# A change to a kernel

A Trainium2 kernel in raw Bass. Each change is traced through the code before it is run; then its result is given, and at the end why.

## The inputs

From the reference program:

~~~python
D_MODEL = 1024
BATCH = 1
SEQ = 512
DEPTH = 1
N_META = 16
RWKV_HEAD_DIM = 64
RWKV_HEADS = D_MODEL // RWKV_HEAD_DIM
RWKV_WIDTH = RWKV_HEADS * RWKV_HEAD_DIM
DECAY_LORA = 64
AAA_LORA = 64
GATE_LORA = 160
RWKV_LN_EPS = 64e-5
DIFF_HEAD_DIM = 64
DIFF_HEADS = D_MODEL // (2 * DIFF_HEAD_DIM)
DIFF_V_DIM = 2 * DIFF_HEAD_DIM
DIFF_QK_WIDTH = 2 * DIFF_HEADS * DIFF_HEAD_DIM
DIFF_V_WIDTH = DIFF_HEADS * DIFF_V_DIM
ROPE_THETA = 500000.0
ROPE_DIM = DIFF_HEAD_DIM // 4
D_FF = 4 * D_MODEL
N_BRANCH = 2
Q_BLOCK = 128
NORM_EPS = 1e-5
SUBLN_EPS = 1e-5
RWKV_COLS = 3 * RWKV_WIDTH + DECAY_LORA + AAA_LORA + GATE_LORA
DIFF_COLS = 2 * DIFF_QK_WIDTH + DIFF_V_WIDTH
GATE_COLS = N_BRANCH * D_MODEL
N_IN = RWKV_COLS + DIFF_COLS + GATE_COLS
_first_inputs = first_inputs
_narrow_inputs = first_inputs
PLE_DIM = 256
N_HEADS = 8
HEAD_DIM = 64
N_KV_HEADS = 2
HEADS_PER_GROUP = N_HEADS // N_KV_HEADS
L_CMP = 32
D_STRIDE = 16
CMP_HIDDEN = 256
L_SLC = 64
N_SEL = 16
EPS = 1e-6
def setup_inputs(seed=0):
    out = dict(first_inputs(seed))
    for name, value in second_inputs(seed + 1).items():
        if name != "x":
            out[name + "_2"] = value
    for name, value in third_inputs(seed + 2).items():
        if name != "x":
            out[name + "_3"] = value
    return out
def setup_inputs(seed=0):
    import zlib
    import numpy as np
    out = dict(_drawn_inputs(seed))
    spreads = {}
    factors = {'g_norm_mlp_3': 2.698}
    for name, (base, spread) in spreads.items():
        noise = np.random.default_rng([zlib.crc32(name.encode()), seed]).standard_normal(out[name].shape)
        drawn = base * np.exp(spread * noise) if base else spread * noise
        out[name] = __import__('jax').numpy.asarray(drawn.astype(out[name].dtype))
    for name, factor in factors.items():
        out[name] = (out[name] * factor).astype(out[name].dtype)
    return out
~~~

## The kernel

This version passes the check below. Parts that the changes do not touch are left out, as marked.

~~~python
import math
from contextlib import ExitStack, contextmanager
import numpy as np
import concourse.bass as bass
from concourse import mybir
F32 = mybir.dt.float32
F32R = mybir.dt.float32r
ALU = mybir.AluOpType
ACT = mybir.ActivationFunctionType
AX_X = mybir.AxisListType.X
P = 128
BANK = 512
class Stage:
    def __init__(self, nc, memory):
        self.nc, self.memory, self.sems = nc, memory, []
    def sb(self, name, shape, dtype=F32):
        return self.memory.enter_context(self.nc.sbuf_tensor(f"{name}_{self.nc.next_id()}", shape, dtype))
    def ps(self, name, shape):
        return self.memory.enter_context(self.nc.psum_tensor(f"{name}_{self.nc.next_id()}", shape, F32))
    def sem(self, name):
        s = self.nc.alloc_semaphore(f"{name}_{self.nc.next_id()}")
        self.sems.append(s)
        return s
# ... lines 24 to 35 left out
    for _ in range(count):
# ... lines 37 to 41 left out
        N, KG, _, KP, _ = w.shape
# ... lines 43 to 50 left out
class Ahead:
    def __init__(self, nc, memory):
        self.loaded, self.times = nc.alloc_semaphore("ahead_loaded"), 0
        self.place = memory.enter_context(nc.sbuf_tensor("ahead", [P, 8, P], F32, side="right"))
# ... lines 55 to 65 left out
def chain(nc, ones, jobs, T, norm, pending=None, ring=4, side=None, loads=(), taps=None, restore=None, ahead=None,
          following=None):
    scale, sums, inner_rstd = norm
    NB = 6
    slabs = [(j, n, i) for j, job in enumerate(jobs) for n in range(job.N) for i in range(len(job.groups))]
    S, A = len(slabs), min(ring - 1, len(slabs))
# ... lines 72 to 437 left out
    def __init__(self, eng, sem, round_no=0, per_round=0):
        self.eng, self.sem, self.n, self.round_no, self.per_round = eng, sem, 0, round_no, per_round
# ... lines 440 to 454 left out
T1 = 528
T2 = 512
# ... lines 457 to 461 left out
def rwkv_project(nc, c, w, w_next, p_next, first, h, fac_scr, early, chunk_decay, bonus_scr, gate_scr):
# ... lines 463 to 465 left out
    with stage(nc) as s:
# ... lines 467 to 489 left out
        def place(n):
            if n >= 27:
                return p_next[:, n - 27, :]
            return low[:, n, 1:T1 + 1] if n < 3 else rkv[(n // 3 - 1) % 2][:, n % 3, 1:T1 + 1]
        def group(i):
            return range(3 * i + 3, min(3 * i + 6, NT))
        with nc.Block() as block:
# ... lines 497 to 596 left out
            def _(act):
# ... lines 598 to 606 left out
                def evict(n):
# ... lines 608 to 612 left out
                    copy(hv(place(n)), acc[n % 2][:, :, 0:H], ACT.Copy).then_inc(evicted, 1)
# ... lines 614 to 649 left out
            def _(dve):
# ... lines 651 to 658 left out
                for i in range(8):
                    vec, fac, bonus, p = vecs[i % 2], facs[i % 2], bonuses[i % 2], rkv[i % 2]
                    def shift(tile, mix, out):
                        src, prev = p[:, tile, 1:T1 + 1], p[:, tile, 0:T1]
# ... lines 663 to 699 left out
def rwkv_tiles(nc, c, y, fac_scr, early, chunk_decay):
# ... lines 701 to 706 left out
    with stage(nc) as s:
# ... lines 708 to 747 left out
        with nc.Block() as block:
# ... lines 749 to 758 left out
            def _(pe):
# ... lines 760 to 771 left out
                            mm = nc.tensor.transpose(ps[:, n * P:(n + 1) * P], f[:, q, TW + w * P:TW + (w + 1) * P], c["ident"][:])
# ... lines 773 to 830 left out
                def values(sl, h, b):
                    if sl == 0:
                        return tokms[b][h, 2, :]
                    e, w = (sl - 1) // W, (sl - 1) % W
                    return toks[b][h, w, 3, half(e)]
# ... lines 836 to 892 left out
                def outputs(i):
                    b = i % 2
                    if i < 7:
                        pe.wait_ge(u0_copied, 2 * (i + 1) + 2)
                    for p in range(2):
                        for w in range(W):
                            for e in range(2):
                                out = psB[p][half(e), w * RC:(w + 1) * RC]
                                mm_(out, toks[b][half(p), w, 3, half(e)], kps[b][half(p), slot(e, w), 1, :], start=True, stop=False)
                                mm = mm_(out, us[b][half(p), slot(e, w), :], bps[b][half(p), slot(e, w), 1, :], start=False, stop=True)
                        mm.then_inc(in_ready, 1)
# ... lines 904 to 945 left out
            def _(act):
# ... lines 947 to 973 left out
                def outputs(i):
                    act.wait_ge(sr_ready, i + 1)
                    if i > 0:
                        act.wait_ge(y_out, 2 * i)
                    copy(ysr[:], psY[:], ACT.Copy).then_inc(sr_copied, 1)
# ... lines 979 to 1014 left out
            def _(dve):
# ... lines 1016 to 1022 left out
                def masked(i, of, banks, ready, done):
                    for e in range(2):
                        dve.wait_ge(ready, 2 * i + e + 1)
                        TT(of[:, slot(e, 0):slot(e, W), :, :], banks[e][:].rearrange("p (w q t) -> p w q t", w=W, q=2),
                           c["causal_pair"][:, None, :, :].broadcast_to([P, W, 2, RC]), ALU.mult).then_inc(done, 1)
# ... lines 1028 to 1076 left out
                def outputs(i):
                    dve.wait_ge(sr_copied, i + 1)
                    yv = y[:, i, RM:T1].rearrange("p (w a t) -> p w a t", w=W, a=2)
                    for p in range(2):
                        dve.wait_ge(in_ready, 2 * i + p + 1)
                        TT(yv[:, :, p, :], psB[p][:, 0:W * RC].rearrange("p (w t) -> p w t", w=W),
                           ysr[:].rearrange("p (w a) t -> p w a t", a=2)[:, :, p, :], ALU.add).then_inc(y_out, 1)
# ... lines 1084 to 1116 left out
class HeadsNorm:
# ... lines 1118 to 1141 left out
    def fetch(self, act, i):
        late = slice(T1 - T2, T1)
# ... lines 1144 to 1149 left out
    def act(self, act, t):
# ... lines 1151 to 1159 left out
        elif t % 3 == 1:
            act.wait_ge(self.eps_ready, i + 1)
            self.nc.scalar.activation(self.var[:], self.var[:], ACT.Sqrt).then_inc(self.root_ready, 1)
    def dve(self, dve, t):
        TT, TS, STT = self.nc.vector.tensor_tensor, self.nc.vector.tensor_scalar, self.nc.vector.scalar_tensor_tensor
# ... lines 1165 to 1171 left out
        elif t % 3 == 1:
# ... lines 1173 to 1186 left out
def qkv(nc, w, x, dst, side):
    N, R, NB, H = len(dst), 3, 3, T1 // 2
# ... lines 1189 to 1192 left out
    with stage(nc) as s:
        wbuf = [s.sb("wbuf", [P, 8, P]) for _ in range(R)]
        whi, wlo = ([s.sb(n, [P, 8, P], F32R) for _ in range(R)] for n in ("whi", "wlo"))
        acc = [s.ps("acc", [P, 2, BANK]) for _ in range(NB)]
# ... lines 1197 to 1200 left out
        with nc.Block() as block:
            @block.sync
            def _(sp):
                for i, ks in enumerate(pieces):
# ... lines 1205 to 1210 left out
            def _(pe):
                side.pe_mean(pe, 0)
                for n in range(N):
# ... lines 1214 to 1217 left out
                    for k in range(8):
                        for i, ks in enumerate(pieces):
                            if n == 0 and k == ks.start:
                                pe.wait_ge(*((piece_lo, i + 1) if i < 3 else (lo_ready, 1)))
                        for h in range(2):
                            for q, (wt, xt) in enumerate(((whi, xhi), (whi, xlo), (wlo, xhi))):
# ... lines 1224 to 1229 left out
            def _(act):
# ... lines 1231 to 1236 left out
                for i, ks in enumerate(pieces):
# ... lines 1238 to 1250 left out
            def _(dve):
# ... lines 1252 to 1255 left out
                for i, ks in enumerate(pieces):
# ... lines 1257 to 1268 left out
class HeadNorm:
# ... lines 1270 to 1280 left out
    def act(self, act, s):
# ... lines 1282 to 1288 left out
        elif s < 12 and s % 3 == 2:
            act.wait_ge(self.mean_ready, h + 1)
            self.nc.scalar.activation(self.rstd[:], self.rstd[:], ACT.Sqrt).then_inc(self.root_ready, 1)
    def dve(self, dve, s):
# ... lines 1293 to 1298 left out
        elif 0 < s < 13 and s % 3 == 0:
# ... lines 1300 to 1307 left out
def diff_attention(nc, c, p, o, subln, busy, ahead, following):
    SCALE = 64 ** -0.5
    M = T1 - T2
    NJ = T2 // P
    NA = 8 * NJ
    LO = BANK - M
    FACTOR, EPS = 1 - LAMBDA_INIT, 1e-5
    with stage(nc) as s:
        lam_in = s.sb("lam_in", [64, 4])
        lam_prod = s.sb("lam_prod", [64, 2])
# ... lines 1318 to 1326 stand in the diff
        least, total = ([s.sb(n, [P, NA]) for _ in range(2)] for n in ("least", "total"))
        share, inv, squares, scale = (s.sb(n, [P, NA]) for n in ("share", "inv", "squares", "scale"))
        unscaled, junk = s.sb("unscaled", [P, NA, P]), s.sb("junk", [P, P])
        diag = [s.sb("diag", [P, P]) for _ in range(4)]
        ps_s = [s.ps("ps_s", [P, 2 * BANK]) for _ in range(2)]
        ps_t, ps_m, ps_o, ps_v = (s.ps(n, [P, BANK]) for n in ("ps_t", "ps_m", "ps_o", "ps_v"))
        loaded, lam_mult, lam_sum, lam_done, lam_ready = (s.sem(n) for n in ("loaded", "lam_mult", "lam_sum", "lam_done", "lam_ready"))
        swap_ready, sin_done, cos_done, rope_done, vt_ready, vt_copied = (
            s.sem(n) for n in ("swap_ready", "sin_done", "cos_done", "rope_done", "vt_ready", "vt_copied"))
# ... lines 1336 to 1359 stand in the diff
                sp.dma_start(lam_in[:], c["lambda_qk"]).then_inc(loaded, 16)
                sp.dma_start(weight[:], subln).then_inc(loaded, 16)
                sp.dma_start(ahead.place[:], following[0, 0]).then_inc(ahead.loaded, 16)
# ... lines 1363 to 1439 stand in the diff
            def _(act):
                def values(i):
                    b = i % 2
# ... lines 1443 to 1450 stand in the diff
                        act.wait_ge(least_ready[e], a + 1)
                        nc.scalar.activation(b[:, 0:n], b[:, 0:n], ACT.Exp, scale=-1.0, bias=least[e][:, a:a + 1],
                                             accum_out=total[e][:, a:a + 1]).then_inc(exp_ready[e], 1)
                def turned_weights(a):
# ... lines 1455 to 1461 stand in the diff
                    act.wait_ge(pv_ready, a + 1)
                    nc.scalar.activation(junk[:], ps_o[:, 0:P], ACT.Square, accum_out=squares[:, a:a + 1])
# ... lines 1464 to 1478 stand in the diff
                for i in range(8):
                    act.wait_ge(turned, NJ * (i + 1))
                    nc.scalar.activation(o[:, i, :], (ps_t, ps_v)[i % 2][:], ACT.Copy, scale=weight[:, i:i + 1]).then_inc(written, 1)
            @block.gpsimd
            def _(pool):
                for i in range(8):
                    r = rot[i % 2]
# ... lines 1486 to 1514 stand in the diff
                    n, col = keys(a), slice(a, a + 1)
                    dve.wait_ge(exp_ready[1], a + 1)
                    nc.vector.reciprocal(inv[:, col], total[1][:, col]).then_inc(inv_ready, 1)
                    dve.wait_ge(exp_ready[0], a + 1)
                    dve.wait_ge(inv_ready, a + 1)
                    TS(share[:, col], inv[:, col], total[0][:, col], neg_lam[:, 0:1], ALU.mult, ALU.mult).then_inc(share_ready, 1)
                    if a > 1:
                        dve.wait_ge(wt_ready, a - 1)
                    dve.wait_ge(share_ready, a + 1)
                    STT(out=wt[a % 2][:, 0:n], in0=sc[1][a % 2][:, 0:n], scalar=share[:, col], in1=sc[0][a % 2][:, 0:n],
                        op0=ALU.mult, op1=ALU.add).then_inc(w_ready, 1)
                chain = Chain(dve, order)
                dve.wait_ge(loaded, 32)
                TT(lam_prod[:], lam_in[:, 0:2], lam_in[:, 2:4], ALU.mult).then_inc(lam_mult, 1)
                TS(weight[:], weight[:], FACTOR, None, ALU.mult).then_inc(weighted, 1)
# ... lines 1530 to 1542 stand in the diff
                chain(TT(scale[:], scale[:], squares[:], ALU.mult))
                TS(scale[:], scale[:], 1.0 / P, EPS, ALU.mult, ALU.add).then_inc(mean_ready, 1)
                dve.wait_ge(root_ready, 1)
                chain(nc.vector.reciprocal(scale[:], scale[:]))
                chain(TT(scale[:], scale[:], inv[:], ALU.mult))
                for a in range(NA):
                    if a >= 4:
                        dve.wait_ge(turned, a - 3)
                    TS(diag[a % 4][:], c["ident"][:], scale[:, a:a + 1], None, ALU.mult).then_inc(diag_ready, 1)
NC2 = (T2 - 32) // 16 + 1
TN = T2 // P
CONV_TAPS = 31
class ConvSteps:
    def __init__(self, nc, c, z, glu, a):
        self.nc, self.taps, self.z, self.glu, self.a = nc, c["conv_taps"], z, glu, a
        self.steps = [(i, j) for j in range(CONV_TAPS) for i in range(4)]
# ... lines 1559 to 1569 left out
    def dve(self, dve, s):
# ... lines 1571 to 1573 left out
        elif 5 <= s < 9:
# ... lines 1575 to 1581 left out
    def emit(self, dve, count):
        for i, j in self.steps[:count]:
# ... lines 1584 to 1592 left out
        self.steps = self.steps[count:]
class ConvNorm:
# ... lines 1595 to 1600 left out
    def pe(self, pe, s, stat):
# ... lines 1602 to 1606 left out
        elif s == 2:
# ... lines 1608 to 1611 left out
    def act(self, act, s):
# ... lines 1613 to 1617 left out
        elif s == 3:
# ... lines 1619 to 1624 left out
        elif s == 4:
            act.wait_ge(self.silu_done, 4)
    def dve(self, dve, s):
        TT, TS = self.nc.vector.tensor_tensor, self.nc.vector.tensor_scalar
# ... lines 1629 to 1634 left out
        elif s == 3:
# ... lines 1636 to 1642 left out
def opening(nc, a, c, both, x, h, far, near, first):
    H = T1 // 2
    W = far.shape[2]
    M = near.shape[1] * near.shape[2]
    names = CONSTANTS[0][2:3] + CONSTANTS[0][1:2] + CONSTANTS[1]
    with stage(nc) as s:
        w, sq, rstd = s.sb("norm_w", [P, 8]), s.sb("squares", [P, 8, T1]), s.sb("rstd", [P, T1])
        rb, rev, res = s.sb("rb", [33, 8]), s.sb("rev", [33, W]), s.sb("res", [33, M])
        cmp_row, rows = s.sb("cmp_row", [8, M]), s.sb("rows", [P, 8, W])
        acc, ps_c = (s.ps(n, [P, 2, BANK]) for n in ("sum_squares", "ps_c"))
        ps_r = [s.ps("ps_r", [P, 2, BANK]) for _ in range(2)]
# ... lines 1654 to 1660 left out
        with nc.Block() as block:
# ... lines 1662 to 1680 left out
            def _(pe):
                pe.wait_ge(tables_in, 48)
                pe.wait_ge(filled, 1)
                for i in range(2):
                    mm = nc.tensor.matmul(ps_c[0:8, i, 0:M // 2], rb[:], res[:, i * M // 2:(i + 1) * M // 2], start=True, stop=True)
# ... lines 1686 to 1691 left out
                for n in range(8):
                    if n > 1:
                        pe.wait_ge(rows_out, n - 1)
                    for i in range(2):
                        mm = nc.tensor.matmul(ps_r[n % 2][:, i, 0:W // 2], rb[:, n:n + 1].broadcast_to([33, P]), rev[:, i * W // 2:(i + 1) * W // 2],
# ... lines 1697 to 1699 left out
            def _(act):
# ... lines 1701 to 1708 left out
                copy(cmp_row[:].rearrange("h (a w) -> h a w", a=2), ps_c[0:8, :, 0:M // 2], ACT.Copy).then_inc(cmp_out, 1)
# ... lines 1710 to 1742 left out
def compress(nc, weights, ident, kv, k_cmp, v_cmp, conv):
    M = 2 * NC2
    with stage(nc) as s:
# ... lines 1746 to 1750 left out
        ps_t, ps_k, ps_v = s.ps("ps_t", [P, BANK]), s.ps("ps_k", [P, BANK]), s.ps("ps_v", [P, BANK])
        conv_order, cleared, win_ready, hid_ready, gelu_ready, tr_ready, tr_copied, out_ready, copied = (s.sem(n) for n in (
            "conv_order", "cleared", "win_ready", "hid_ready", "gelu_ready", "tr_ready", "tr_copied", "out_ready", "copied"))
        with nc.Block() as block:
# ... lines 1755 to 1792 left out
            def _(act):
                for b in range(2):
                    act.wait_ge(hid_ready, b + 1)
                    nc.scalar.activation(act_out[b][:], ps_h[b][0:M, 0:256], ACT.Gelu_apprx_tanh).then_inc(gelu_ready, 1)
                act.wait_ge(tr_ready, 1)
                nc.scalar.activation(hid[:].rearrange("p a m -> p (a m)"), ps_t[:, 0:4 * M], ACT.Copy).then_inc(tr_copied, 1)
                act.wait_ge(out_ready, 1)
                nc.scalar.activation(k_cmp[:], ps_k[:, 0:NC2], ACT.Copy)
                nc.scalar.activation(v_cmp[:], ps_v[0:NC2, 0:P], ACT.Copy).then_inc(copied, 1)
def nsa_attention(nc, c, q, kv, ng, far, near, bias_cmp, k_cmp, v_cmp, o, conv, busy):
# ... lines 1803 to 1805 left out
    with stage(nc) as s:
        sig = s.sb("sig", [P, T2])
        gate = s.sb("gate", [P, TN, 32])
        vt = s.sb("vt", [P, 2, TN, P])
# ... lines 1810 to 1816 left out
        ps_s = [[s.ps("ps_s", [P, BANK]) for _ in range(2)] for _ in range(2)]
        ps_t, ps_o = [s.ps("ps_t", [P, BANK]) for _ in range(2)], [s.ps("ps_o", [P, BANK]) for _ in range(2)]
        sig_ready, vt_ready, vt_copied, q_ready = (s.sem(n) for n in ("sig_ready", "vt_ready", "vt_copied", "q_ready"))
        bias_in, cmp_in = [s.sem("bias_in") for _ in range(2)], s.sem("cmp_in")
        sc_ready, least_ready, exp_ready, wt_ready, wt_copied = (
            [s.sem(n) for _ in range(2)] for n in ("sc_ready", "least_ready", "exp_ready", "wt_ready", "wt_copied"))
# ... lines 1823 to 1826 left out
        def keys(p):
            return NC2 if p % 3 == 2 else P * ((p // 3) % TN + 1)
        def rows(e):
            return slice(64 * e, 64 * e + 64)
        with nc.Block() as block:
            @block.sync
            def _(sp):
                for i in range(4):
                    if i > 1:
                        for e in range(2):
                            sp.wait_ge(least_ready[e], 3 * TN * (i - 1))
# ... lines 1838 to 1844 left out
            def _(pe):
                def scores(p):
# ... lines 1847 to 1850 left out
                    for e in range(2):
                        if p > 1:
                            pe.wait_ge(least_ready[e], p - 1)
                    warm(nc, ps_s[0][p % 2], busy, 14 if p == 0 else 4 if br == 2 else 1)
                    for e in range(2):
                        k = k_cmp[rows(e), :] if br == 2 else kv[rows(e), 2 + 2 * br, 0:n]
                        nc.tensor.matmul(ps_s[e][p % 2][:, 0:n], qs[rows(e), i, qi * P:(qi + 1) * P], k, start=True, stop=True).then_inc(sc_ready[e], 1)
                def turn(p):
                    n = keys(p)
                    for e in range(2):
                        w = pr[e][p % 3]
                        pe.wait_ge(exp_ready[e], p + 1)
                        if p > 0:
                            pe.wait_ge(wt_copied[e], p)
                        if p % 3 == 2:
                            mm = nc.tensor.transpose(ps_t[e][0:NC2, 0:P], w[:, 0:NC2], c["ident"][:])
                        else:
                            for j in range(n // P):
                                mm = nc.tensor.transpose(ps_t[e][:, j * P:(j + 1) * P], w[:, j * P:(j + 1) * P], c["ident"][:])
                        mm.then_inc(wt_ready[e], 1)
                def weigh(p):
                    i, qi, br = unit(p)
                    g = p // 3
                    if br == 0 and g > 1:
                        pe.wait_ge(scaled, g - 1)
                        pe.wait_ge(written, g - 1)
                    for e in range(2):
                        pe.wait_ge(wt_copied[e], p + 1)
                        out = ps_o[g % 2][:, (3 * e + PLACE[br]) * 64:(3 * e + PLACE[br] + 1) * 64]
                        w = wT[e][p % 2]
                        if br == 2:
                            mm = nc.tensor.matmul(out, w[0:NC2, 0, :], v_cmp[:, rows(e)], start=True, stop=True)
                        else:
                            for j in range(qi + 1):
                                mm = nc.tensor.matmul(out, w[:, j, :], vt[:, br, j, rows(e)], start=(j == 0), stop=(j == qi))
                    mm.then_inc(pv_ready, 1)
                def turn_back(g):
                    pe.wait_ge(joined_ready, g + 1)
                    nc.tensor.transpose(ps_o[g % 2][:, 384:512], joined[g % 2][:].rearrange("p e d -> p (e d)"), c["ident"][:]).then_inc(turned, 1)
                pe.wait_ge(sig_ready, 1)
                for j in range(TN):
                    nc.tensor.transpose(ps_t[0][:, j * P:(j + 1) * P], sig[:, j * P:(j + 1) * P], c["ident"][:])
                for b in range(2):
                    for j in range(TN):
                        mm = nc.tensor.transpose(ps_o[b][:, j * P:(j + 1) * P], kv[:, 3 + 2 * b, j * P:(j + 1) * P], c["ident"][:])
                mm.then_inc(vt_ready, 1)
                for p in range(NP + 6):
                    if p < NP:
                        scores(p)
                    if p == 2:
                        pe.wait_ge(vt_copied, 1)
# ... lines 1902 to 1908 left out
            def _(act):
# ... lines 1910 to 1913 left out
                for b in range(2):
                    cp = copy(vt[:, b, :, :].rearrange("p j d -> p (j d)"), ps_o[b][:], ACT.Copy)
                cp.then_inc(vt_copied, 1)
                def powers(p):
                    g, br = p // 3, p % 3
                    for e in range(2):
                        b = pr[e][p % 3][:, 0:keys(p)]
                        at = 3 * e + PLACE[br]
                        act.wait_ge(least_ready[e], p + 1)
                        copy(b, b, ACT.Exp, scale=-1.0, bias=least[e][:, p:p + 1], accum_out=total[:, g, at:at + 1]).then_inc(exp_ready[e], 1)
                def turned_weights(p):
                    n = keys(p)
                    act.wait_ge(wt_ready[0], p + 1)
                    if p > 1:
                        act.wait_ge(pv_ready, p - 1)
                    if p % 3 == 2:
                        cp = copy(wT[0][p % 2][0:NC2, 0, :], ps_t[0][0:NC2, 0:P], ACT.Copy)
                    else:
                        cp = copy(wT[0][p % 2][:].rearrange("p j t -> p (j t)")[:, 0:n], ps_t[0][:, 0:n], ACT.Copy)
                    cp.then_inc(wt_copied[0], 1)
                def write(g):
                    i, qi = g // TN, g % TN
                    act.wait_ge(turned, g + 1)
                    copy(o[:, i, qi * P:(qi + 1) * P], ps_o[g % 2][:, 384:512], ACT.Copy).then_inc(written, 1)
# ... lines 1938 to 1945 left out
            def _(dve):
# ... lines 1947 to 1949 left out
                dve.wait_ge(vt_copied, 1)
                def maxima(p):
# ... lines 1952 to 1957 left out
                    for e in range(2):
# ... lines 1959 to 1961 left out
                        dve.wait_ge(sc_ready[e], p + 1)
                        nc.vector.tensor_tensor_reduce(out=pr[e][p % 3][:, 0:n], in0=ps_s[e][p % 2][:, 0:n], in1=b, scale=-1.0, scalar=-3 * NEG,
                                                       op0=ALU.add, op1=ALU.min, accum_out=least[e][:, p:p + 1]).then_inc(least_ready[e], 1)
                def turned_weights(p):
                    n = keys(p)
                    dve.wait_ge(wt_ready[1], p + 1)
                    if p > 1:
                        dve.wait_ge(pv_ready, p - 1)
                    if p % 3 == 2:
                        cp = nc.vector.tensor_copy(wT[1][p % 2][0:NC2, 0, :], ps_t[1][0:NC2, 0:P])
                    else:
                        cp = nc.vector.tensor_copy(wT[1][p % 2][:].rearrange("p j t -> p (j t)")[:, 0:n], ps_t[1][:, 0:n])
                    cp.then_inc(wt_copied[1], 1)
                def join(g):
# ... lines 1976 to 1983 left out
                    TT(t[:].rearrange("p e b d -> p (e b) d"), ps_o[g % 2][:, 0:384].rearrange("p (m d) -> p m d", d=64),
                       share[:, g, :, None].broadcast_to([P, 6, 64]), ALU.mult).then_inc(scaled, 1)
# ... lines 1986 to 2036 left out
        TT, TS, STT, scan = (self.nc.vector.tensor_tensor, self.nc.vector.tensor_scalar, self.nc.vector.scalar_tensor_tensor,
                             self.nc.vector.tensor_tensor_scan)
# ... lines 2039 to 2062 left out
class GlaGates:
# ... lines 2064 to 2066 left out
    def prepare(self, s_, evicted_d):
        self.evicted_d = evicted_d
        self.wl, self.bl = s_.sb("wl", [16, 512]), s_.sb("bl", [P, 4])
        self.w_in, self.x_ready, self.lin_ready, self.abs_ready, self.pow_ready, self.ln_ready, self.steps, self.cum_ready, self.far_arg, self.far_exp = (
            s_.sem(n) for n in ("w_in", "x_ready", "lin_ready", "abs_ready", "pow_ready", "ln_ready", "steps", "cum_ready", "far_arg", "far_exp"))
# ... lines 2072 to 2100 left out
    def dve(self, dve, s):
        TT, TS, STT, scan = (self.nc.vector.tensor_tensor, self.nc.vector.tensor_scalar, self.nc.vector.scalar_tensor_tensor,
                             self.nc.vector.tensor_tensor_scan)
# ... lines 2104 to 2112 left out
        elif s == 11:
            dve.wait_ge(self.ln_ready, 1)
            STT(out=lin, in0=lin, scalar=0.0, in1=self.pos, op0=ALU.min, op1=ALU.subtract).then_inc(self.steps, 1)
            dve.wait_ge(self.steps, 1)
            TS(lin, lin, 1.0 / 16, None, ALU.mult).then_inc(self.steps, 1)
        elif s in (12, 13):
            dve.wait_ge(self.steps, 2)
            for h in range(2 * (s - 12), 2 * (s - 12) + 2):
                scan(cum[:, h, :], self.c["chunk_start128"][:], lin[:, h, :], 0.0, ALU.mult, ALU.add).then_inc(self.cum_ready, 1)
        elif s == 14:
            dve.wait_ge(self.cum_ready, 4)
            bw, fw = (ap[:].rearrange("p h (n t) -> p (h n) t", t=GW) for ap in (cum, far))
            TT(fw, bw[:, :, GW - 1:GW].broadcast_to([P, 4 * GNW, GW]), bw, ALU.subtract).then_inc(self.far_arg, 1)
# ... lines 2126 to 2144 left out
def mlstm(nc, c, z, rows, o):
    with stage(nc) as s:
        gcol = s.sb("gcol", [P, TN, 4])
        vt, mb, em = ([s.sb(n, [P, T2]) for _ in range(2)] for n in ("vt", "mb", "em"))
# ... lines 2149 to 2151 left out
        ps_v = ps_e
        ps_k, ps_o, ps_d = ([s.ps(n, [P, BANK]) for _ in range(2)] for n in ("ps_k", "ps_o", "ps_d"))
# ... lines 2154 to 2157 left out
        with nc.Block() as block:
            @block.tensor
            def _(pe):
# ... lines 2161 to 2170 left out
                        mm = nc.tensor.transpose(ps_v[:, j * P:(j + 1) * P], z[:, 8 + h, j * P:(j + 1) * P], c["ident"][:])
# ... lines 2172 to 2178 left out
                def values(h, j):
                    g, n = TN * h + j, T2 - j * P
                    if j == 0:
                        pe.wait_ge(v_copied, h + 1)
                        if h > 1:
                            pe.wait_ge(done, h - 1)
                    pe.wait_ge(pt_ready, g + 1)
                    nc.tensor.matmul(ps_o[h % 2][:, j * P:T2], vt[h % 2][:, j * P:(j + 1) * P], pt[g % 2][:, 0:n], start=(j == 0), stop=(j == TN - 1))
                    nc.tensor.matmul(ps_d[h % 2][:, j * P:T2], c["ones"][:], pt[g % 2][:, 0:n], start=(j == 0), stop=(j == TN - 1)).then_inc(o_ready, 1)
                for j in range(TN):
                    mm = nc.tensor.transpose(ps_b[:, 4 * j:4 * j + 4], rows[:, 0, j * P:(j + 1) * P], c["ident"][0:4, 0:4])
# ... lines 2190 to 2210 left out
            def _(act):
# ... lines 2212 to 2215 left out
                def prelude(h):
# ... lines 2217 to 2223 left out
                    copy(vt[h % 2][:], ps_v[:], ACT.Copy).then_inc(v_copied, 1)
# ... lines 2225 to 2237 left out
            def _(dve):
# ... lines 2239 to 2249 left out
                def weights(h, j):
                    g, n = TN * h + j, T2 - j * P
                    dve.wait_ge(ex_ready, g + 1)
                    dve.wait_ge(kq_ready, g + 1)
                    if g > 1:
                        dve.wait_ge(o_ready, g - 1)
                    STT(out=pt[g % 2][:, 0:n], in0=ps_k[g % 2][:, 0:n], scalar=K_SCALE, in1=ex[g % 2][:, 0:n], op0=ALU.mult,
                        op1=ALU.mult).then_inc(pt_ready, 1)
# ... lines 2258 to 2265 left out
                def divide(h):
                    chain(TT(den[:], den[:], z[:, 12 + h, :], ALU.mult))
                    TT(o[:, h, :], ps_o[h % 2][:], den[:], ALU.mult).then_inc(done, 1)
# ... lines 2269 to 2291 left out
GW = 128
GNW = T2 // GW
SMALL = 32
def gla(nc, c, z, o, weight, diags, cum, far, dec):
    NB = 4 * GNW
# ... lines 2297 to 2299 left out
    with stage(nc) as s:
# ... lines 2301 to 2303 left out
        scores, vt = s.sb("scores", [P, NB, GW]), s.sb("vt", [P, NB, P])
# ... lines 2305 to 2342 left out
                        mm = nc.tensor.transpose(psT[(h + 1) % 2][:, n * P:(n + 1) * P], z[:, 8 + h, n * P:(n + 1) * P], c["ident"][:])
# ... lines 2344 to 2349 left out
                        mm = nc.tensor.transpose(psT[(h + 1) % 2][:, n * P:(n + 1) * P], ring[2][:, h, n * P:(n + 1) * P], c["ident"][:])
# ... lines 2351 to 2556 left out
def gdn(nc, c, z, rows, o, weight, u, grown, diags, state0):
# ... lines 2558 to 2561 left out
    with stage(nc) as s:
# ... lines 2563 to 2566 left out
        row = diags[0:4, :]
# ... lines 2568 to 2609 left out
        with nc.Block() as block:
# ... lines 2611 to 2614 left out
            def _(pe):
# ... lines 2616 to 2618 left out
                        mm = nc.tensor.transpose(psC[1][:, (r * W + v) * 4:(r * W + v + 1) * 4], rows[:, row_no, v * P:(v + 1) * P], c["ident"][0:4, 0:4])
# ... lines 2620 to 2625 left out
                        mm = nc.tensor.transpose(turn_bank[h][:, v * P:(v + 1) * P], zt(4 + h, v * P, P), c["ident"][:])
# ... lines 2627 to 2634 left out
                    mm = nc.tensor.transpose(psC[3][0:4, v * P:(v + 1) * P], neg_beta[:, v, :], c["ident"][:])
# ... lines 2636 to 2642 left out
                def inner(bank, g, left, right):
                    for sl in range(NG):
                        h, v = 2 * g + sl // W, sl % W
                        for p in range(2):
                            lo, n = chunk(2 * v + p)
# ... lines 2648 to 2657 left out
                        mm = nc.tensor.transpose(turn_bank[h][:, v * P:(v + 1) * P], zt(8 + h, v * P, P), c["ident"][:])
# ... lines 2659 to 2700 left out
                for g in range(2):
                    for sl in range(NG):
                        for p in range(2):
                            bank = (psA, psB)[p][g]
# ... lines 2705 to 2708 left out
                for n in range(DN):
# ... lines 2710 to 2717 left out
                    lo, m = chunk(n)
# ... lines 2719 to 2799 left out
            def _(dve):
# ... lines 2801 to 2815 left out
                for h in range(4):
                    dve.wait_ge(k_ready, h + 1)
                    src = turn_bank[h][:].rearrange("p (w d) -> p w d", d=P)
# ... lines 2819 to 2896 left out
def resident(nc, memory, name, shape):
    return memory.enter_context(nc.sbuf_tensor(f"{name}_{nc.next_id()}", shape, F32))
# ... lines 2899 to 2908 left out
def overlaid(nc, memory, name, shape, side=None):
    with nc.sbuf_tensor(f"{name}_plain_{nc.next_id()}", shape, F32, side=side) as plain:
        pass
    return plain, memory.enter_context(nc.sbuf_tensor(f"{name}_round_{nc.next_id()}", shape, F32R, side=side))
# ... lines 2913 to 2960 left out
def second_block(nc, a, x, h, ones_ident, far, near, kept, linear, norm, ahead, pending, to_next):
# ... lines 2962 to 2966 left out
    with ExitStack() as m:
        c = with_constants(nc, m, {**a, **ones_ident}, CONSTANTS[2])
        ones = c["ones"]
        with ExitStack() as m1:
            glu = resident(nc, m1, "glu", [P, 4, CONV_TAPS - 1 + T2])
            conv, conv_lo = overlaid(nc, m1, "conv", [P, 4, T2])
            with ExitStack() as m2:
                z = act(m2, "z", 19)
                steps = ConvSteps(nc, c, z, glu, conv)
# ... lines 2976 to 3061 left out
        chain(nc, ones, jobs, T2, norm, ahead=ahead.take(), side=HeadNorm(nc, ones, o_m, a["norm_mlstm_3"], norm[1][1], norm[2]))
def program(nc, a, out):
    with ExitStack() as memory:
# ... lines 3065 to 3069 left out
        both = resident(nc, memory, "both", [P, 2, 8])
# ... lines 3071 to 3074 left out
        near = nc.dram_tensor("bias_by_residue", (8, 16, 62), F32).ap()
# ... lines 3076 to 3220 left out
~~~

## The check

Each version is built for the chip and then run in the instruction-level simulator with its race detector on. The run must end, and the outputs must be finite and agree with the reference within bounds. A version can fail by a data race, a semaphore race, a deadlock, NaN or inf, wrong values, a read of memory that it has not written, or a refusal by the build. The simulator fills memory that was never written with NaN and refuses most reads of bytes that still belong to an earlier tile.

## Change 1, to the kernel above

~~~diff
--- before.py
+++ after.py
@@ -1318,9 +1318,10 @@
         lam_exp = s.sb("lam_exp", [P, 2])
         neg_lam = s.sb("neg_lam", [P, 1])
         weight = s.sb("weight", [P, 8])
-        rot = [s.sb("rot", [P, 2, T1]) for _ in range(2)]
-        swapped = [s.sb("swapped", [P, T1]) for _ in range(2)]
-        vt, vtm = [s.sb("vt", [P, NJ, P]) for _ in range(2)], [s.sb("vtm", [M, P]) for _ in range(2)]
+        rot = [s.sb("rot", [P, 2, T2]) for _ in range(2)]
+        swapped = [s.sb("swapped", [P, T2]) for _ in range(2)]
+        vt, vtm = [s.sb("vt", [P, NJ, P]) for _ in range(2)], s.sb("vtm", [M, 8, P])
+        meta, meta_swapped = s.sb("meta", [P, 8, M]), s.sb("meta_swapped", [P, 8, M])
         sc = [[s.sb("sc", [P, T1]) for _ in range(2)] for _ in range(2)]
         wt = [s.sb("wt", [P, T1]) for _ in range(2)]
         wT, wTm = [s.sb("wT", [P, NJ, P]) for _ in range(2)], [s.sb("wTm", [M, P]) for _ in range(2)]
@@ -1336,24 +1337,20 @@
         sc_ready, least_ready, exp_ready = ([s.sem(n) for _ in range(2)] for n in ("sc_ready", "least_ready", "exp_ready"))
         inv_ready, share_ready, w_ready, wt_ready, wt_copied, pv_ready, o_copied = (
             s.sem(n) for n in ("inv_ready", "share_ready", "w_ready", "wt_ready", "wt_copied", "pv_ready", "o_copied"))
+        vtm_ready, vtm_copied, meta_swap, meta_sin, meta_cos, meta_done = (
+            s.sem(n) for n in ("vtm_ready", "vtm_copied", "meta_swap", "meta_sin", "meta_cos", "meta_done"))
         order, mean_ready, root_ready, scale_ready, diag_ready, turned, written, weighted = (
             s.sem(n) for n in ("order", "mean_ready", "root_ready", "scale_ready", "diag_ready", "turned", "written", "weighted"))
+        BLOCKS = (3, 0, 1, 2)
         def head(a):
             return a // NJ
+        def block_of(a):
+            return BLOCKS[a % NJ]
         def keys(a):
-            return M + P * (a % NJ + 1)
-        def steps():
-            for i in range(8):
-                yield i, None
-                for j in range(NJ):
-                    yield i, NJ * i + j
-            for _ in range(3):
-                yield None, None
-        def lagging():
-            past = [None, None, None]
-            for i, a in steps():
-                yield i, a, past[-1], past[-2], past[-3]
-                past = past[1:] + [a]
+            return M + P * (block_of(a) + 1)
+        def place(e, a):
+            start = (LO, 0, BANK, 0)[a % NJ]
+            return ps_s[e][:, start:start + keys(a)]
         with nc.Block() as block:
             @block.sync
             def _(sp):
@@ -1363,77 +1360,84 @@
             @block.tensor
             def _(pe):
                 warm(nc, ps_m, busy, 10)
+                def metas():
+                    for i in range(8):
+                        mm = nc.tensor.transpose((ps_t, ps_m)[i // 4][0:M, i % 4 * P:(i % 4 + 1) * P], p[i + 16][:, 0:M], c["ident"][:])
+                    mm.then_inc(vtm_ready, 1)
+                    for i in range(8):
+                        mm = nc.tensor.matmul(ps_s[1][:, M * i:M * (i + 1)], c["rope_swap"][:], p[i + 8][:, 0:M], start=True, stop=True)
+                    mm.then_inc(meta_swap, 1)
                 def swaps(i):
                     for e in range(2):
                         if i > 0:
-                            pe.wait_ge(least_ready[e], NJ * i)
-                        src = p[i + 8 * e]
-                        if e == 1:
-                            nc.tensor.matmul(ps_s[e][:, LO:BANK], c["rope_swap"][:], src[:, 0:M], start=True, stop=True)
-                        nc.tensor.matmul(ps_s[e][:, BANK:2 * BANK], c["rope_swap"][:], src[:, M:T1], start=True, stop=True).then_inc(swap_ready, 1)
+                            pe.wait_ge(least_ready[e], NJ * i - 1)
+                        nc.tensor.matmul(ps_s[e][:, BANK:2 * BANK], c["rope_swap"][:], p[i + 8 * e][:, M:T1], start=True, stop=True).then_inc(swap_ready, 1)
                 def values(i):
                     if i > 0:
                         pe.wait_ge(vt_copied, i)
-                    nc.tensor.transpose(ps_s[0][0:M, 0:P], p[i + 16][:, 0:M], c["ident"][:])
                     for j in range(NJ):
                         mm = nc.tensor.transpose(ps_v[:, j * P:(j + 1) * P], p[i + 16][:, M + j * P:M + (j + 1) * P], c["ident"][:])
                     mm.then_inc(vt_ready, 1)
                 def scores(a):
-                    i, j = head(a), a % NJ
+                    i, b = head(a), block_of(a)
                     r = rot[i % 2]
-                    if j == 0:
+                    if a == 0:
+                        pe.wait_ge(meta_done, 1)
+                    if a % NJ == 0:
                         pe.wait_ge(rope_done, 2 * i + 2)
-                        pe.wait_ge(vt_copied, i + 1)
-                    else:
-                        for e in range(2):
-                            pe.wait_ge(least_ready[e], a)
                     for e in range(2):
-                        h = slice(64 * e, 64 * e + 64)
-                        nc.tensor.matmul(ps_s[e][:, LO:BANK], r[h, 0, j * P:(j + 1) * P], r[h, 1, 0:M], start=True, stop=True)
-                    for e in range(2):
-                        h = slice(64 * e, 64 * e + 64)
-                        nc.tensor.matmul(ps_s[e][:, BANK:LO + keys(a)], r[h, 0, j * P:(j + 1) * P], r[h, 1, M:keys(a)],
-                                         start=True, stop=True).then_inc(sc_ready[e], 1)
+                        h, to = slice(64 * e, 64 * e + 64), place(e, a)
+                        q = r[h, 0, b * P:(b + 1) * P]
+                        free = a if a % NJ < 2 else a - 1
+                        if free > 0:
+                            pe.wait_ge(least_ready[e], free)
+                        nc.tensor.matmul(to[:, 0:M], q, meta[h, i, :], start=True, stop=True)
+                        nc.tensor.matmul(to[:, M:keys(a)], q, r[h, 1, 0:keys(a) - M], start=True, stop=True).then_inc(sc_ready[e], 1)
                 def turn(a):
                     pe.wait_ge(w_ready, a + 1)
                     if a > 0:
                         pe.wait_ge(wt_copied, a)
+                    else:
+                        pe.wait_ge(vtm_copied, 1)
                     w = wt[a % 2]
                     nc.tensor.transpose(ps_m[0:M, 0:P], w[:, 0:M], c["ident"][:])
-                    for b in range(a % NJ + 1):
+                    for b in range(block_of(a) + 1):
                         mm = nc.tensor.transpose(ps_t[:, b * P:(b + 1) * P], w[:, M + b * P:M + (b + 1) * P], c["ident"][:])
                     mm.then_inc(wt_ready, 1)
                 def weigh(a):
-                    i, n = head(a) % 2, a % NJ + 1
+                    i, n = head(a) % 2, block_of(a) + 1
                     pe.wait_ge(wt_copied, a + 1)
                     pe.wait_ge(vt_copied, head(a) + 1)
                     if a > 0:
                         pe.wait_ge(o_copied, a)
-                    nc.tensor.matmul(ps_o[:, 0:P], wTm[a % 2][:], vtm[i][:], start=True, stop=False)
+                    nc.tensor.matmul(ps_o[:, 0:P], wTm[a % 2][:], vtm[:, head(a), :], start=True, stop=False)
                     for b in range(n):
                         mm = nc.tensor.matmul(ps_o[:, 0:P], wT[a % 2][:, b, :], vt[i][:, b, :], start=False, stop=(b == n - 1))
                     mm.then_inc(pv_ready, 1)
                 def scaled(a):
-                    i, j = head(a), a % NJ
+                    i, j = head(a), block_of(a)
                     bank = (ps_t, ps_v)[i % 2]
                     pe.wait_ge(diag_ready, a + 1)
-                    if j == 0 and i >= 2:
+                    if a % NJ == 0 and i >= 2:
                         pe.wait_ge(written, i - 1)
                     mm = nc.tensor.matmul(bank[:, j * P:(j + 1) * P], unscaled[:, a, :], diag[a % 4][:], start=True, stop=True)
                     mm.then_inc(turned, 1)
                 pe.wait_ge(lam_mult, 1)
                 nc.tensor.matmul(ps_o[:, 0:2], c["ones"][0:64, :], lam_prod[:], start=True, stop=True).then_inc(lam_sum, 1)
                 pe.wait_ge(lam_done, 1)
-                for i, a, _, a2, a3 in lagging():
-                    if a is not None:
+                swaps(0)
+                metas()
+                values(0)
+                for a in range(NA + 3):
+                    if a < NA:
                         scores(a)
-                    elif i is not None:
-                        swaps(i)
-                        values(i)
-                    if a2 is not None:
-                        turn(a2)
-                    if a3 is not None:
-                        weigh(a3)
+                    if a < NA - 1 and a % NJ == NJ - 1:
+                        swaps(head(a) + 1)
+                        values(head(a) + 1)
+                    if 2 <= a < NA + 2:
+                        turn(a - 2)
+                    if a >= 3:
+                        weigh(a - 3)
                 for a in range(NA):
                     scaled(a)
             @block.scalar
@@ -1443,8 +1447,7 @@
                     act.wait_ge(vt_ready, i + 1)
                     if i > 1:
                         act.wait_ge(pv_ready, NJ * (i - 1))
-                    nc.scalar.activation(vt[b][:].rearrange("p j d -> p (j d)"), ps_v[:], ACT.Copy)
-                    nc.scalar.activation(vtm[b][:], ps_s[0][0:M, 0:P], ACT.Copy).then_inc(vt_copied, 1)
+                    nc.scalar.activation(vt[b][:].rearrange("p j d -> p (j d)"), ps_v[:], ACT.Copy).then_inc(vt_copied, 1)
                 def powers(a):
                     for e in range(2):
                         b, n = sc[e][a % 2], keys(a)
@@ -1455,7 +1458,7 @@
                     act.wait_ge(wt_ready, a + 1)
                     if a > 1:
                         act.wait_ge(pv_ready, a - 1)
-                    n = a % NJ + 1
+                    n = block_of(a) + 1
                     nc.scalar.activation(wTm[a % 2][:], ps_m[0:M, 0:P], ACT.Copy)
                     nc.scalar.activation(wT[a % 2][:, 0:n, :].rearrange("p j t -> p (j t)"), ps_t[:, 0:n * P], ACT.Copy).then_inc(wt_copied, 1)
                 def outputs(a):
@@ -1464,15 +1467,20 @@
                     nc.scalar.activation(unscaled[:, a, :], ps_o[:, 0:P], ACT.Copy).then_inc(o_copied, 1)
                 act.wait_ge(lam_sum, 1)
                 nc.scalar.activation(lam_exp[:], ps_o[:, 0:2], ACT.Exp).then_inc(lam_done, 1)
-                for i, a, _, a2, a3 in lagging():
-                    if a is not None:
+                act.wait_ge(vtm_ready, 1)
+                for b, bank in enumerate((ps_t, ps_m)):
+                    cp = nc.scalar.activation(vtm[:, 4 * b:4 * b + 4, :].rearrange("m h d -> m (h d)"), bank[0:M, :], ACT.Copy)
+                cp.then_inc(vtm_copied, 1)
+                values(0)
+                for a in range(NA + 3):
+                    if a < NA:
                         powers(a)
-                    elif i is not None:
-                        values(i)
-                    if a2 is not None:
-                        turned_weights(a2)
-                    if a3 is not None:
-                        outputs(a3)
+                    if a < NA - 1 and a % NJ == NJ - 1:
+                        values(head(a) + 1)
+                    if 2 <= a < NA + 2:
+                        turned_weights(a - 2)
+                    if a >= 3:
+                        outputs(a - 3)
                 act.wait_ge(mean_ready, 1)
                 nc.scalar.activation(scale[:], scale[:], ACT.Sqrt).then_inc(root_ready, 1)
                 act.wait_ge(weighted, 1)
@@ -1486,29 +1494,39 @@
                     if i > 1:
                         for e in range(2):
                             pool.wait_ge(sc_ready[e], NJ * (i - 1))
-                    nc.gpsimd.tensor_tensor(r[:, 0, 0:T2], p[i][:, M:T1], c["rope_cos"][:, M:T1], ALU.mult).then_inc(cos_done, 1)
-                    nc.gpsimd.tensor_tensor(r[:, 1, :], p[i + 8], c["rope_cos"][:], ALU.mult).then_inc(cos_done, 1)
+                    for e in range(2):
+                        nc.gpsimd.tensor_tensor(r[:, e, :], p[i + 8 * e][:, M:T1], c["rope_cos"][:, M:T1], ALU.mult).then_inc(cos_done, 1)
+                    if i == 0:
+                        for n in range(8):
+                            nc.gpsimd.tensor_tensor(meta[:, n, :], p[n + 8][:, 0:M], c["rope_cos"][:, 0:M], ALU.mult).then_inc(meta_cos, 1)
+                    for e in range(2):
+                        pool.wait_ge(cos_done, 2 * i + e + 1)
+                        pool.wait_ge(sin_done, 2 * i + e + 1)
+                        nc.gpsimd.tensor_tensor(r[:, e, :], r[:, e, :], swapped[e][:], ALU.add).then_inc(rope_done, 1)
             @block.vector
             def _(dve):
                 TT, TS, STT = nc.vector.tensor_tensor, nc.vector.tensor_scalar, nc.vector.scalar_tensor_tensor
                 def rope(i):
                     r = rot[i % 2]
-                    for e, (lo, n) in enumerate(((M, T2), (0, T1))):
+                    for e in range(2):
                         dve.wait_ge(swap_ready, 2 * i + e + 1)
                         if i > 0:
                             dve.wait_ge(rope_done, 2 * i)
-                        TT(swapped[e][:, 0:n], ps_s[e][:, LO + lo:2 * BANK], c["rope_sin"][:, lo:T1], ALU.mult).then_inc(sin_done, 1)
-                    for e, n in enumerate((T2, T1)):
-                        dve.wait_ge(sin_done, 2 * i + e + 1)
-                        dve.wait_ge(cos_done, 2 * i + e + 1)
-                        TT(r[:, e, 0:n], r[:, e, 0:n], swapped[e][:, 0:n], ALU.add).then_inc(rope_done, 1)
+                        TT(swapped[e][:], ps_s[e][:, BANK:2 * BANK], c["rope_sin"][:, M:T1], ALU.mult).then_inc(sin_done, 1)
+                def rope_meta():
+                    dve.wait_ge(meta_swap, 1)
+                    TT(meta_swapped[:], ps_s[1][:, 0:8 * M].rearrange("p (h m) -> p h m", m=M), c["rope_sin"][:, None, 0:M].broadcast_to([P, 8, M]),
+                       ALU.mult).then_inc(meta_sin, 1)
+                    dve.wait_ge(meta_sin, 1)
+                    dve.wait_ge(meta_cos, 8)
+                    TT(meta[:], meta[:], meta_swapped[:], ALU.add).then_inc(meta_done, 1)
                 def maxima(a):
                     n = keys(a)
                     if a > 1:
                         dve.wait_ge(w_ready, a - 1)
                     for e in range(2):
                         dve.wait_ge(sc_ready[e], a + 1)
-                        nc.vector.tensor_tensor_reduce(out=sc[e][a % 2][:, 0:n], in0=ps_s[e][:, LO:LO + n], in1=c["mask128"][:, T1 - n:T1],
+                        nc.vector.tensor_tensor_reduce(out=sc[e][a % 2][:, 0:n], in0=place(e, a), in1=c["mask128"][:, T1 - n:T1],
                                                        scale=-SCALE, scalar=-NEG, op0=ALU.add, op1=ALU.min,
                                                        accum_out=least[e][:, a:a + 1]).then_inc(least_ready[e], 1)
                 def weights(a):
@@ -1530,13 +1548,15 @@
                 dve.wait_ge(lam_done, 1)
                 chain(TT(neg_lam[:], lam_exp[:, 1:2], lam_exp[:, 0:1], ALU.subtract))
                 chain(TS(neg_lam[:], neg_lam[:], -LAMBDA_INIT, None, ALU.add))
-                for i, a, a1, _, _ in lagging():
-                    if a is not None:
+                rope(0)
+                rope_meta()
+                for a in range(NA + 1):
+                    if a < NA:
                         maxima(a)
-                    elif i is not None:
-                        rope(i)
-                    if a1 is not None:
-                        weights(a1)
+                    if a < NA - 1 and a % NJ == NJ - 1:
+                        rope(head(a) + 1)
+                    if a >= 1:
+                        weights(a - 1)
                 chain(nc.vector.reciprocal(inv[:], total[0][:]))
                 chain(TT(scale[:], inv[:], inv[:], ALU.mult))
                 dve.wait_ge(o_copied, NA)
~~~

### Trace

1. Hunks, with M = 16, NJ = 4, NA = 32, LO = 496, BANK = 512.
- Buffers: `rot`, `swapped` shrink to T2; `vtm` becomes `[M, 8, P]`; `meta`, `meta_swapped` are new.
- Six new semaphores; `BLOCKS = (3, 0, 1, 2)`; `keys`, `place(e, a)`; `lagging` removed.
- PE: new `metas` (`ps_t`, `ps_m`, `ps_s[1][:, 0:128]`); `swaps` waits `NJ * i - 1`; `scores` uses `place` and `free`, drops `vt_copied`; `turn(0)` waits `vtm_copied`; new loop.
- ACT: `vtm` copied once; new loop.
- Pool: cos products, `meta` products, and the rope add that raises `rope_done`.
- DVE: `rope` keeps the sin product; `rope_meta`; `maxima` reads `place`; new loop.

2. `place` by a % 4, columns of `ps_s[e]`, whose first bank is 0:512 and second 512:1024.
- 0: block 3, keys 528, 496:1024, both banks; matmuls 496:512 and 512:1024, each inside one bank.
- 1: block 0, keys 144, 0:144, first bank.
- 2: block 1, keys 272, 512:784, second bank.
- 3: block 2, keys 400, 0:400, first bank.
All matmuls are `start=True, stop=True`; the Trainium skill, "PSUM — Partial Sum Buffer", states that this clears bits, not data, so the meta columns survive the second matmul.

3. Do the `free` waits cover the last DVE read of the bank written? `least_ready[e]` reaches a + 1 after `maxima(a)`.
- a = 1: free 1, maxima(0) done, first bank free.
- a = 2: free 1; writes the second bank, last read by maxima(0); maxima(1) reads the first bank meanwhile.
- a = 3: free 2, maxima(1) done; writes the first bank while maxima(2) reads the second.
- a = 4: free 4, maxima(3) done; the sin reads of the second bank precede `rope_done >= 4`.
- a = 31: free 30, maxima(29) done, first bank.
`swaps(1)` follows `scores(3)` and waits `least_ready[e] >= 3`: maxima(2), the last reader of the second bank, is done; maxima(3) reads only the first. `swaps(7)` waits 27, maxima(26), a % 4 = 2. Each write finds its bank released.

4. Row tiles: e = 0 uses partitions 0:64 and writes `ps_s[0]`, e = 1 uses 64:128 and writes `ps_s[1]`; the two tensors own separate banks. A full-array swap followed by a row-tile score in the second bank is separated by `rope_done`. In the other direction, `swaps(i)` waits for maxima of the last score in that bank. The meta swaps into `ps_s[1]` first bank are followed by `scores(0)` only after `meta_done`.

5. Start on PE: `swaps(0)` writes second banks, then `metas` writes `ps_s[1][:, 0:128]` in the first bank, while DVE `rope(0)` reads `ps_s[e][:, BANK:2 * BANK]`: different banks. `rope_meta` waits `meta_swap >= 1`, raised by the last of eight matmuls; the Trainium skill, "TensorE: Matmul & The Clock Gate", states that matmuls end in program order, so one increment covers all eight. The same holds for `vtm_ready` and for `warm` writing `ps_m` earlier. ACT reads `ps_t`, `ps_m` after `vtm_ready`; the next PE writes there are in `turn(0)`, behind `pe.wait_ge(vtm_copied, 1)`. `weigh(0)` follows `turn(0)`, so `vtm` is written before its read. Layout: head i lands in bank i // 4, columns (i % 4)·128, and `vtm[:, 4 * b:4 * b + 4, :]` matches.

6. `meta`: Pool writes eight slices, `meta_cos` reaches 8; DVE waits `meta_sin` 1 and `meta_cos` 8 before the add. All operands are SBUF for Pool. The broadcast `c["rope_sin"][:, None, 0:M]` keeps partitions in dim 0, one PSUM input. SBUF growth per partition: `vtm` 4096 against 1024 bytes, `meta` pair 1024, less 384 from the shrink, about 3.7 KiB; the total cannot be formed.

7. Pool loop. i = 0: cos products raise `cos_done` to 2; adds wait `cos_done`, `sin_done` ≥ 1, 2, raising `rope_done` to 2. i = 1: cos products into `rot[1]`, `cos_done` 4; adds wait `sin_done` 3, 4. i = 2 waits `sc_ready[e] >= 4`, all scores of head 0 done, before overwriting `rot[0]`. i = 7 waits 24. Each semaphore has one producing engine. `dve.wait_ge(rope_done, 2 * i)` holds the overwrite of `swapped[e]` until both adds of head i − 1 are done. Can Pool cores raise `cos_done` ambiguously? Each instruction completes only when all eight cores finish, and each core takes instructions in order, so value k means instruction k. `rope_done` ends at 16, which `scores(28)` needs.

8. Deadlock at the head boundary? PE at a = 3: scores(3), swaps(1), values(1), turn(1), weigh(0). swaps(1) needs maxima(2), which needs `w_ready >= 1` from weights(0), issued by DVE at a = 1, needing powers(0). DVE at a = 3: maxima(3), rope(1) after `swap_ready` 3, 4, then weights(2), needing `wt_ready >= 1` from turn(0), issued at a = 2. turn(1) needs `w_ready` 2 (DVE a = 2) and `wt_copied` 1 (ACT a = 2). ACT at a = 3: powers(3), values(1), turned_weights(1), outputs(0), in PE's order. ACT `values(2)` at a = 7 waits `pv_ready >= 4`: weigh(3) is issued by PE at a = 6, needing `wt_copied` 4 (ACT a = 5) and `o_copied` 3 (ACT a = 5). PE at a = 7 before `vt_ready` needs `least_ready` 7: maxima(6) needs `w_ready` 5, weights(4) at DVE a = 5 needs turn(2), PE a = 4. No cycle forms. Tail: weights(31) at a = 32, turn(31) at 33, weigh(31) at 34.

9. The dropped `vt_copied` wait in `scores` guarded `ps_s[0][0:M, 0:P]`, no longer used for values. `ps_v` rewrite waits `vt_copied >= i`; `vt[b]` rewrite waits `pv_ready >= NJ * (i - 1)`, the last weigh of head i − 2. `sc[e][a % 2]` is rewritten after `w_ready >= a - 1`, which implies powers(a − 2). Widths vary, but maxima, powers, weights and turn all use `keys(a)`, so only written columns are read.

10. Values. `mask128[:, T1 - n:T1]` follows `keys`; keys 0:M come from `meta[h, i, :]`, the rest from `r[h, 1, 0:keys(a) - M]`, which now starts at token M. `scaled(a)` writes columns `block_of(a) * P`, with `unscaled` and `scale` indexed by a. The `written` wait sits on the first matmul of a head, a % NJ == 0; ACT reads after `turned >= NJ * (i + 1)`. `scaled(0)` into `ps_t` follows `diag_ready`, behind `o_copied >= NA`; `ps_v` was last read before `vt_copied` 8, waited in weigh(28).

11. No race, cycle or wrong index was found. The riskiest new access is `swaps(i)` writing the second bank of `ps_s[e]` while maxima(4i − 1) reads the first; `pe.wait_ge(least_ready[e], NJ * i - 1)` closes it, given starts `(LO, 0, BANK, 0)`. The remaining uncertainty is the unsummed SBUF growth. The forecast is a pass.

Verdict before the run: it passes the check (chance of passing: 82 in 100).

### Result

The version passed the check. It also gave the right result on a Trainium2 chip.

## Why change 1 passed

A near version failed with a data race:

~~~text
PsumBankConflict: PSUM bank conflict (core 0): DVE READ(ps_s_10611) and the earlier PE WRITE(ps_s_10611) both use PSUM bank 0, partitions 0-31, and nothing orders them: the earlier instruction is PE instruction #6412 and engine DVE is only synchronized with PE instructions through #6409.
Prior Instruction I-10683 :  PE Matmult out=[dt.float32@ps_s_10611_set:[[1024, 128], [1, 144]]] in=[dt.float32@rot_10579_set+528:[[1056, 64], [1, 144]], dt.float32@rot_10579_set:[[1056, 64], [1, 128]]] start_tensor_calc=True stop_tensor_calc=True tile_size=(64, 128) tile_position=(0, 0)  update:S[sc_ready_10628]++1
[cut]
~~~

From that version to this one (the hunks that bear on the fault; 11 others are left out):

~~~diff
--- before.py
+++ after.py
@@ -1347,7 +1350,6 @@
             return M + P * (block_of(a) + 1)
         def place(e, a):
-            n = keys(a)
             start = (LO, 0, BANK, 0)[a % NJ]
-            return ps_s[e][:, start:start + n]
+            return ps_s[e][:, start:start + keys(a)]
         with nc.Block() as block:
             @block.sync
@@ -1382,16 +1389,15 @@
                         h, to = slice(64 * e, 64 * e + 64), place(e, a)
                         q = r[h, 0, b * P:(b + 1) * P]
-                        if a > 1:
-                            pe.wait_ge(least_ready[e], a - 1)
-                        if a % NJ == 0:
-                            nc.tensor.matmul(to[:, 0:M], q, r[h, 1, 0:M], start=True, stop=True)
-                            mm = nc.tensor.matmul(to[:, M:T1], q, r[h, 1, M:T1], start=True, stop=True)
-                        else:
-                            mm = nc.tensor.matmul(to, q, r[h, 1, 0:keys(a)], start=True, stop=True)
-                        mm.then_inc(sc_ready[e], 1)
+                        free = a if a % NJ < 2 else a - 1
+                        if free > 0:
+                            pe.wait_ge(least_ready[e], free)
+                        nc.tensor.matmul(to[:, 0:M], q, meta[h, i, :], start=True, stop=True)
+                        nc.tensor.matmul(to[:, M:keys(a)], q, r[h, 1, 0:keys(a) - M], start=True, stop=True).then_inc(sc_ready[e], 1)
                 def turn(a):
                     pe.wait_ge(w_ready, a + 1)
                     if a > 0:
                         pe.wait_ge(wt_copied, a)
+                    else:
+                        pe.wait_ge(vtm_copied, 1)
                     w = wt[a % 2]
                     nc.tensor.transpose(ps_m[0:M, 0:P], w[:, 0:M], c["ident"][:])
~~~

The tightest place is the reuse of the two banks of `ps_s[e]` by `scores(a)`. With starts `(LO, 0, BANK, 0)`, a % 4 = 0 writes columns 496:1024, in both banks; a % 4 = 1 writes 0:144, in the first. The columns are disjoint, but the Trainium skill, "PSUM — Partial Sum Buffer", states that two engines on one bank and quadrant collide even on disjoint columns; the message applies the same rule.

The near version waited `if a > 1: pe.wait_ge(least_ready[e], a - 1)`. At a = 1 nothing held PE, so the 144-column score could write the first bank while `maxima(0)` read 496:512 of it. The message shows that write, `[1, 144]` into `ps_s_10611` with `sc_ready_10628`, against a DVE read in bank 0; the read is likely `maxima(0)`, and the pair is likely a = 1, the first trip of that width.

`free = a if a % NJ < 2 else a - 1` closes it: a = 1 waits `least_ready[e] >= 1`, raised by `maxima(0)`, and a = 4 waits 4, `maxima(3)`, which reads 0:400. At a % 4 = 2 and 3 the previous read lies in the other bank, so a − 1 suffices. Before the change every `scores` with j > 0 waited `least_ready[e] >= a`. The right result on the chip is a separate run.

The trace in hindsight. The forecast was right, decided by steps 2 and 3: "a = 1: free 1, maxima(0) done, first bank free" is the access that failed in the near version. Step 11 ranked `swaps(i)` riskiest; the near run points to `scores` at a % 4 = 1.

Step 8's "PE at a = 7 before `vt_ready` needs `least_ready` 7" holds: `swaps(2)` waits `NJ * 2 - 1` = 7. Step 6 is off only in "about 3.7 KiB": its own terms, 3072 + 1024 - 384, give 3712 bytes, about 3.6 KiB. 

The unsummed SBUF growth of step 6, 3712 bytes per partition, is settled by the build. Step 5 rested on the left-out `warm`, step 10 on the unprinted `mask128`.

To carry over. When a change lets PE write one bank of a PSUM tensor while another engine reads the other, list per trip which banks each write and each read touch, including reads that span both, and check that the wait value covers the last reader of the bank, not of the columns.
